# A change to a kernel

A Trainium2 kernel in Tile. Each change is traced through the code before it is run; then its result is given, and at the end why.

## The inputs

From the reference program:

~~~python
D_MODEL = 1024
BATCH = 1
SEQ = 1024
DEPTH = 1
CHUNK = 64
M_HEADS = 4
M_HEAD_DIM = D_MODEL // M_HEADS
M_WIDTH = M_HEADS * M_HEAD_DIM
CONV_K = 4
SGU_BLOCK = 128
SGU_GROUPS = 4
SGU_WIDTH = D_MODEL
SGU_GROUP_DIM = SGU_WIDTH // SGU_GROUPS
D_FF = 2816
PROJ_SIZES = (M_WIDTH, M_WIDTH, M_WIDTH, M_WIDTH, M_HEADS, M_HEADS, 2 * SGU_WIDTH, D_MODEL, D_MODEL)
N_PROJ = 4 * M_WIDTH + 2 * M_HEADS + 2 * SGU_WIDTH + 2 * D_MODEL
RMS_EPS = 1e-6
LN_EPS = 1e-5
kernel_name = "hybrid_mlstm_sgu_macaron_block"
_drawn_inputs = setup_inputs
def setup_inputs(seed: int = 0) -> dict:
    key = jax.random.key(seed)
    ks = jax.random.split(key, 20)
    L = DEPTH
    def nrm(k, shape, scale):
        return jax.random.normal(k, shape, jnp.float32) * scale
    return {
        'x': nrm(ks[0], (BATCH, SEQ, D_MODEL), 1.0),
        'ffn1_norm_g': 1.0 + nrm(ks[1], (L, D_MODEL), 0.05),
        'ffn1_w_in': nrm(ks[2], (L, D_MODEL, 2 * D_FF), D_MODEL ** -0.5),
        'ffn1_w_out': nrm(ks[3], (L, D_FF, D_MODEL), D_FF ** -0.5),
        'mix_norm_g': 1.0 + nrm(ks[4], (L, D_MODEL), 0.05),
        'w_mix_in': nrm(ks[5], (L, D_MODEL, N_PROJ), D_MODEL ** -0.5),
        'mlstm_conv_w': nrm(ks[6], (L, CONV_K, 2 * M_WIDTH), CONV_K ** -0.5),
        'mlstm_conv_b': nrm(ks[7], (L, 2 * M_WIDTH), 0.01),
        'mlstm_b_igate': nrm(ks[8], (L, M_HEADS), 0.1),
        'mlstm_b_fgate': jnp.linspace(3.0, 6.0, M_HEADS, dtype=jnp.float32) + nrm(ks[9], (L, M_HEADS), 0.1),
        'mlstm_head_norm_g': 1.0 + nrm(ks[10], (L, M_WIDTH), 0.05),
        'sgu_norm_g': 1.0 + nrm(ks[11], (L, SGU_WIDTH), 0.05),
        'sgu_norm_b': nrm(ks[12], (L, SGU_WIDTH), 0.01),
        'sgu_w_s': nrm(ks[13], (L, SGU_GROUPS, SGU_BLOCK, SGU_BLOCK), SGU_BLOCK ** -0.5),
        'sgu_b_s': 1.0 + nrm(ks[14], (L, SGU_GROUPS, SGU_BLOCK), 0.1),
        'w_mix_out': nrm(ks[15], (L, D_MODEL, D_MODEL), D_MODEL ** -0.5),
        'ffn2_norm_g': 1.0 + nrm(ks[16], (L, D_MODEL), 0.05),
        'ffn2_w_in': nrm(ks[17], (L, D_MODEL, 2 * D_FF), D_MODEL ** -0.5),
        'ffn2_w_out': nrm(ks[18], (L, D_FF, D_MODEL), D_FF ** -0.5),
        'final_norm_g': 1.0 + nrm(ks[19], (D_MODEL,), 0.05),
    }
def setup_inputs(seed=0):
    import zlib
    import numpy as np
    out = dict(_drawn_inputs(seed))
    spreads = {}
    factors = {'mlstm_conv_b': 8.0,
     'mlstm_b_igate': 64.0,
     'mlstm_head_norm_g': 4.565,
     'sgu_norm_g': 4.238,
     'sgu_norm_b': 31.478,
     'ffn2_norm_g': 3.236,
     'sgu_b_s': 2.774}
    for name, (base, spread) in spreads.items():
        noise = np.random.default_rng([zlib.crc32(name.encode()), seed]).standard_normal(out[name].shape)
        drawn = base * np.exp(spread * noise) if base else spread * noise
        out[name] = __import__('jax').numpy.asarray(drawn.astype(out[name].dtype))
    for name, factor in factors.items():
        out[name] = (out[name] * factor).astype(out[name].dtype)
    return out
~~~

## The kernel

This version passes the check below. Parts that the changes do not touch are left out, as marked.

~~~python
from contextlib import ExitStack
import concourse.bass as bass
import concourse.tile as tile
from concourse import mybir
from concourse.masks import make_identity
from concourse._compat import with_exitstack
F32 = mybir.dt.float32
F32R = mybir.dt.float32r
AF = mybir.ActivationFunctionType
ALU = mybir.AluOpType
P = 128
S = 1024
D = 1024
# ... lines 14 to 20 stand in the diff
NC = NH // CK
RMS_EPS = 1e-6
LN_EPS = 1e-5
@with_exitstack
def block_body(ctx, tc, x, ffn1_norm_g, ffn1_w_in, ffn1_w_out, mix_norm_g, w_mix_in, mlstm_conv_w,
               mlstm_conv_b, mlstm_b_igate, mlstm_b_fgate, mlstm_head_norm_g, sgu_norm_g, sgu_norm_b,
               sgu_w_s, sgu_b_s, w_mix_out, ffn2_norm_g, ffn2_w_in, ffn2_w_out, final_norm_g, out):
    nc = tc.nc
    V, A, PE, G = nc.vector, nc.scalar, nc.tensor, nc.gpsimd
    x = x[0]
# ... lines 31 to 37 stand in the diff
    psum = {}
    def open_psum(stack, n, **bufs):
        for tag, b in bufs.items():
            psum[tag] = stack.enter_context(
                tc.tile_pool(name=f"{tag}{n}", bufs=b, space=bass.MemoryType.PSUM, reuse_waits="tile"))
# ... lines 43 to 49 stand in the diff
        return bank("ml")
    def load_tokens(h):
        ts = []
        for t in range(4):
            xt = bigp.tile([P, D], F32, tag="big", name="xtok")
            nc.sync.dma_start(out=xt, in_=x[h * NH + t * P:h * NH + (t + 1) * P, :])
            ts.append(xt)
        return ts
    tok = [load_tokens(0), None]
    warm = cst.tile([P, 1], F32, name="warm")
    G.memset(warm, 1.0)
    A.activation(out=warm, in_=warm, func=AF.Sqrt)
    ident = cst.tile([P, P], F32, name="ident")
    make_identity(nc, ident)
    ones = cst.tile([P, P], F32, name="ones")
    G.memset(ones, 1.0)
    rows = t512()[:, 0:P]
    at = 0
    col = {}
    for nm, src in (("g1", ffn1_norm_g), ("gm", mix_norm_g), ("g2", ffn2_norm_g), ("hg", mlstm_head_norm_g),
                    ("sg", sgu_norm_g), ("sb", sgu_norm_b), ("cb", mlstm_conv_b)):
        n = src.shape[-1] // P
        nc.sync.dma_start(out=rows[at:at + n, :], in_=src[0].rearrange("(a p) -> a p", p=P))
        col[nm] = at
        at += n
    for j in range(4):
        nc.sync.dma_start(out=rows[at:at + 16, :], in_=mlstm_conv_w[0, j].rearrange("(a p) -> a p", p=P))
        col["cw%d" % j] = at
        at += 16
    pt = psm()
    PE.transpose(out=pt[:, 0:P], in_=rows, identity=ident)
    par = cst.tile([P, P], F32, name="par")
# ... lines 82 to 88 stand in the diff
        raw = rawp.tile([P, n, nc_], F32, tag="raw", name="raw")
        rs = slice(ks[0] * P, (ks[0] + n) * P)
        nc.sync.dma_start(out=raw[:, 0:n, 0:2 * P],
                          in_=w_rows[rs, c0:c0 + 2 * P].rearrange("(k p) c -> p k c", p=P))
# ... lines 93 to 103 stand in the diff
        if todo:
            todo.pop(0)()
    def feature_pair(w_rows, c0, act, tag, kgroups=((0, 1, 2, 3), (4, 5, 6, 7)), ready=None, ts=slice(0, NH)):
        banks = [None, None]
        last = kgroups[-1][-1]
        first = kgroups[0][0]
        for ks in kgroups:
            w = ready.pop(0) if ready else load_unit(w_rows, ks, c0)
            for j in range(2):
                if banks[j] is None:
                    banks[j] = bank(tag)[:, ts]
                for i, k in enumerate(ks):
                    for pi, (a, b) in enumerate(PROD):
                        PE.matmul(out=banks[j], lhsT=w[:, a, i, j * P:(j + 1) * P], rhs=act[k][:, b, ts],
                                  start=(k == first and pi == 0), stop=(k == last and pi == 2))
        return banks
    def token_pair(w_rows, c0, act):
        banks = [None, None]
        for u, ks in enumerate(((0, 1, 2, 3), (4, 5, 6, 7))):
            w = load_unit(w_rows, ks, c0)
            for t in range(4):
                if banks[t // 2] is None:
                    banks[t // 2] = bank("mm")
                o = banks[t // 2][:, (t % 2) * 2 * P:(t % 2 + 1) * 2 * P]
                for i, k in enumerate(ks):
                    for pi, (a, b) in enumerate(PROD):
                        PE.matmul(out=o, lhsT=act[k][:, b, t * P:(t + 1) * P], rhs=w[:, a, i, :],
                                  start=(t % 2 == 0 and k == 0 and pi == 0),
                                  stop=(t % 2 == 1 and k == 7 and pi == 2), skip_group_check=True)
        return banks
    def token_pair_wide(w_rows, c0, extra, act):
        ws = [load_unit(w_rows, ks, c0, extra) for ks in ((0, 1, 2), (3, 4, 5), (6, 7))]
# ... lines 136 to 145 left out
    def split(src, dst):
        A.copy(out=dst[:, 0, :], in_=src)
        V.tensor_tensor(out=dst[:, 1, :], in0=src, in1=dst[:, 0, :].bitcast(F32), op=ALU.subtract)
    def newton(v, r, pool, n):
        t = pool.tile([P, n], F32, tag=f"nw{n}", name="nw")
        V.tensor_tensor(out=t, in0=r, in1=r, op=ALU.mult)
        V.tensor_tensor(out=t, in0=t, in1=v, op=ALU.mult)
        V.tensor_scalar(out=t, in0=t, scalar1=-0.5, scalar2=1.5, op0=ALU.mult, op1=ALU.add)
        V.tensor_tensor(out=r, in0=r, in1=t, op=ALU.mult)
    def split2(src, dst):
        A.copy(out=dst[:, 0], in_=src)
        V.tensor_tensor(out=dst[:, 1], in0=src, in1=dst[:, 0].bitcast(F32), op=ALU.subtract)
    class Stats:
        def __init__(self, n=4):
            self.acc, self.n = None, n
        def add(self, src):
            if self.acc is None:
                self.acc = sp.tile([P, NH], F32, tag="acc", name="acc", bufs=1)[:, 0:self.n * P]
                A.activation(out=self.acc, in_=src, func=AF.Square)
            else:
                sq = t512()[:, 0:self.n * P]
                A.activation(out=sq, in_=src, func=AF.Square)
                V.tensor_tensor(out=self.acc, in0=self.acc, in1=sq, op=ALU.add)
        def rstd(self):
            ps, n = psm(), self.n
            for t in range(n):
                PE.matmul(out=ps[:, t:t + 1], lhsT=self.acc[:, t * P:(t + 1) * P], rhs=ones[:, 0:1],
                          start=(t == 0), stop=(t == n - 1), skip_group_check=True)
            v = sp.tile([P, n], F32, tag=f"var{n}", name="var")
            V.tensor_scalar(out=v, in0=ps[:, 0:n], scalar1=1.0 / D, scalar2=RMS_EPS, op0=ALU.mult, op1=ALU.add)
            r = sp.tile([P, n], F32, tag=f"rstd{n}", name="rstd")
            A.activation(out=r, in_=v, func=AF.Sqrt)
            V.reciprocal(out=r, in_=r)
            newton(v, r, sp, n)
            return r
        def bcast(self):
            r = self.rstd()
            dg = t512()
            for t in range(4):
                V.tensor_scalar(out=dg[:, t * P:(t + 1) * P], in0=ident, scalar1=r[:, t:t + 1], scalar2=None,
# ... lines 186 to 192 stand in the diff
        res = [bigp.tile([P, 2, NH], F32R, tag="big", name="xn") for _ in range(KT)]
        def one(d):
            src = srcs[d]() if callable(srcs[d]) else srcs[d]
            t = t512()
            V.scalar_tensor_tensor(out=t, in0=src, scalar=pc(gname, d), in1=bc, op0=ALU.mult, op1=ALU.mult)
            split(t, res[d])
        for d in range(KT):
            if later:
                todo.append(lambda d=d: one(d))
# ... lines 202 to 272 stand in the diff
        Mp = pool("Mp", 8)
        qp = pool("qp", 1)
        xrp = pool("xrp", 2)
        prp = pool("prp", 2)
# ... lines 277 to 282 stand in the diff
        G.memset(v.bitcast(F32), 0.0)
        G.memset(v.bitcast(F32)[:, 0, :, HD:HD + 1], 1.0)
        halo = c1.tile([P, 16, 3], F32, name="halo")
        G.memset(halo, 0.0)
        Cst = [c1.tile([P, 2, HD + 2], F32, name=f"C{h}") for h in range(HEADS)]
        def gates(gT):
            f = gT[:, :, 4:8]
            sm = lambda n: ss.tile([P, NC, 4], F32, tag=n, name=n)
            u, z, z2, hh, mn = sm("u"), sm("z"), sm("z2"), sm("hh"), sm("mn")
            V.scalar_tensor_tensor(out=u, in0=f, scalar=-1.0, in1=f, op0=ALU.mult, op1=ALU.max)
            A.activation(out=u, in_=u, func=AF.Exp, scale=-1.0)
            V.tensor_scalar(out=z, in0=u, scalar1=2.0, scalar2=None, op0=ALU.add)
            V.reciprocal(out=z, in_=z)
            V.tensor_tensor(out=z, in0=z, in1=u, op=ALU.mult)
            V.tensor_tensor(out=z2, in0=z, in1=z, op=ALU.mult)
            V.tensor_scalar(out=hh, in0=z2, scalar1=1.0 / 13.0, scalar2=None, op0=ALU.mult)
            for n in (11.0, 9.0, 7.0, 5.0, 3.0):
                V.scalar_tensor_tensor(out=hh, in0=hh, scalar=1.0 / n, in1=z2, op0=ALU.add, op1=ALU.mult)
            V.scalar_tensor_tensor(out=hh, in0=hh, scalar=1.0, in1=z, op0=ALU.add, op1=ALU.mult)
            V.tensor_scalar(out=mn, in0=f, scalar1=0.0, scalar2=None, op0=ALU.min)
            V.scalar_tensor_tensor(out=mn, in0=hh, scalar=-2.0, in1=mn, op0=ALU.mult, op1=ALU.add)
            pl = psm()
            for c in range(NC):
                PE.transpose(out=pl[0:4, c * P:(c + 1) * P], in_=mn[:, c, :], identity=ident)
            lf = t512()
            A.copy(out=lf[0:4, :], in_=pl[0:4, :])
            pi_ = psm()
            for c in range(NC):
                PE.transpose(out=pi_[0:4, c * P:(c + 1) * P], in_=gT[:, c, 0:4], identity=ident)
# ... lines 312 to 350 left out
        def rsqrt(v, n, eps, scale=1.0):
            a = ss.tile([P, n], F32, tag=f"rs{n}", name="rs")
# ... lines 353 to 358 left out
        def sgu_v(xn):
            gz = [bigp.tile([P, D], F32, tag="big", name="gz") for _ in range(4)]
            stt = ss.tile([P, 4, 4, 6], F32, tag="stt", name="stt", bufs=1)
            gT = ss.tile([P, NC, 8], F32, tag="gT", name="gT")
            for c in range(4):
# ... lines 364 to 367 left out
                for t in range(4):
                    if c == 0:
                        V.tensor_tensor(out=gT[:, t, :], in0=b[t][:, 2 * P:2 * P + 8], in1=bif, op=ALU.add)
                        src = b[t][:, 0:2 * P]
                    else:
                        src = b[t // 2][:, (t % 2) * 2 * P:(t % 2 + 1) * 2 * P]
                    dst = gz[t][:, c * 2 * P:(c + 1) * 2 * P]
# ... lines 375 to 386 left out
        def sgu_mix(gz):
            Ms = []
            for ct in range(KT):
                ps = psm()
# ... lines 391 to 426 left out
        def mlstm(h, half, q, k, v, gt):
            rd, tk = gt
            bc = mbp.tile([P, 2, NH], F32, tag="mbc", name="mbc")
# ... lines 430 to 509 left out
            rs = rsqrt(vr, NC, LN_EPS)
# ... lines 511 to 515 left out
        def fillers(h, xn, Ms):
            Gt = []
            b = feature_pair(wmi, CO + h * HD, xn, "mm")
            for j in range(2):
                g = gp.tile([P, NH], F32, tag="G", name="G")
                A.activation(out=g, in_=b[j], func=AF.Sigmoid)
                Gt.append(g)
            for cb, fn in ((CGM, AF.Sigmoid), (CU, AF.Gelu), (CGS, AF.Sigmoid)):
                b = feature_pair(wmi, cb + h * HD, xn, "mm")
                for j in range(2):
                    t = t512()
                    A.activation(out=t, in_=b[j], func=fn)
                    dst = Gt[j] if cb == CGM else Ms[2 * h + j]
                    V.tensor_tensor(out=dst, in0=dst, in1=t, op=ALU.mult)
            return Gt
        def merge(h, num, Gt, Ms):
            for j in range(2):
                ph = psm()
                for c in range(NC):
                    PE.transpose(out=ph[:, c * P:(c + 1) * P], in_=num[:, c, j * P:(j + 1) * P], identity=ident)
                t = t512()
                V.scalar_tensor_tensor(out=t, in0=ph, scalar=pc("hg", 2 * h + j), in1=Gt[j], op0=ALU.mult, op1=ALU.mult)
                V.tensor_tensor(out=Ms[2 * h + j], in0=Ms[2 * h + j], in1=t, op=ALU.add)
        def mix_out(half, Ms):
            mh = []
            for ct in range(KT):
                mt = bigp.tile([P, 2, NH], F32R, tag="big", name="mh")
                split(Ms[ct], mt)
                mh.append(mt)
            st = Stats()
            for d in range(0, KT, 2):
# ... lines 547 to 572 stand in the diff
                num = mlstm(h, half, *cur, gt)
                Gt = fillers(h, xn, Ms)
                merge(h, num, Gt, Ms)
                if h + 1 < HEADS:
                    cur = qkv(h + 1, xn)
                if h == 0:
# ... lines 579 to 610 stand in the diff
                V.tensor_scalar(out=v, in0=v, scalar1=1.0 / D, scalar2=RMS_EPS, op0=ALU.mult, op1=ALU.add)
                r = sp.tile([P, 1], F32, tag="r1", name="r1", bufs=4)
                A.activation(out=r, in_=v, func=AF.Sqrt)
# ... lines 614 to 707 stand in the diff
_OUTS = [((1, 1024, 1024), 'float32')]
def kernel(**inputs):
    import numpy as _np
    import concourse.bacc as _bacc
    import concourse.tile as _tile
    from concourse import mybir as _mybir
    from concourse.bass_utils import run_bass_kernel_spmd as _run
    nc = _bacc.Bacc("TRN2", target_bir_lowering=False, num_devices=1)
    arrays, args = {}, []
    for name in _INS:
        a = _np.ascontiguousarray(inputs[name])
        arrays[f"in_{name}_dram"] = a
        args.append(nc.dram_tensor(f"in_{name}_dram", a.shape, _mybir.dt.from_np(a.dtype), kind="ExternalInput").ap())
    for i, (shape, dtype) in enumerate(_OUTS):
        args.append(nc.dram_tensor(f"out_{i}_dram", shape, _mybir.dt.from_np(_np.dtype(dtype)), kind="ExternalOutput").ap())
# ... lines 723 to 726 left out
~~~

## The check

Each version is built for the chip and then run in the instruction-level simulator with its race detector on. The run must end, and the outputs must be finite and agree with the reference within bounds. A version can fail by a data race, a semaphore race, a deadlock, NaN or inf, wrong values, a read of memory that it has not written, or a refusal by the build. The simulator fills memory that was never written with NaN and refuses most reads of bytes that still belong to an earlier tile. Tile gives a tile its slot at its first write; tiles of one tag take their slots in the order in which the code first writes them, while other ready work may be reordered; a deadlock over slots is found when the kernel is built.

## Change 1, to the kernel above

~~~diff
--- before.py
+++ after.py
@@ -14,7 +14,9 @@
 NH = 512
 KT = D // P
 DFF = 2816
-BLOCKS = [(0, 8), (8, 8), (16, 6)]
+NF = DFF // P
+BLOCKS = [(0, 3), (3, 3), (6, 3), (9, 3), (12, 3), (15, 3), (18, 2), (20, 2)]
+AHEAD = 5
 HEADS = 4
 HD = 256
 CK = 128
@@ -31,7 +33,6 @@
     out = out[0]
     cst = ctx.enter_context(tc.tile_pool(name="cst", bufs=1))
     rawp = ctx.enter_context(tc.tile_pool(name="rawp", bufs=3))
-    wp = ctx.enter_context(tc.tile_pool(name="wp", bufs=3))
     bigp = ctx.enter_context(tc.tile_pool(name="bigp", bufs=16))
     tp = ctx.enter_context(tc.tile_pool(name="tp", bufs=5))
     sp = ctx.enter_context(tc.tile_pool(name="sp", bufs=2))
@@ -43,7 +44,7 @@
     def bank(tag):
         return psum[tag].tile([P, NH], F32, tag=tag, name=tag)
     f1 = ExitStack()
-    open_psum(f1, 1, mm=3, po=3, ml=2)
+    open_psum(f1, 1, mm=6, ml=2)
     def t512():
         return tp.tile([P, NH], F32, tag="t512", name="t512")
     def psm():
@@ -82,7 +83,7 @@
     V.tensor_copy(out=par, in_=pt[:, 0:P])
     def pc(nm, i):
         return par[:, col[nm] + i:col[nm] + i + 1]
-    xd = [[tc.dram_tile([P, KT, NH], F32, name=f"xd{s}{h}") for h in range(2)] for s in range(2)]
+    xd = [[[tc.dram_tile([P, NH], F32, name=f"xd{s}{h}{d}") for d in range(KT)] for h in range(2)] for s in range(3)]
     def load_unit(w_rows, ks, c0, extra=None):
         n = len(ks)
         nc_ = 2 * P if extra is None else 2 * P + extra[1]
@@ -93,11 +94,12 @@
         if extra is not None:
             nc.sync.dma_start(out=raw[:, 0:n, 2 * P:nc_],
                               in_=w_rows[rs, extra[0]:extra[0] + extra[1]].rearrange("(k p) c -> p k c", p=P))
-        w = wp.tile([P, 2, n, nc_], F32R, tag="w", name="w")
+        w = wpool[0].tile([P, 2, n, nc_], F32R, tag="w", name="w")
         A.copy(out=w[:, 0, 0:n, :], in_=raw[:, 0:n, :])
         V.tensor_tensor(out=w[:, 1, 0:n, :], in0=raw[:, 0:n, :], in1=w[:, 0, 0:n, :].bitcast(F32),
                         op=ALU.subtract)
         return w
+    wpool = [None]
     PROD = ((0, 0), (0, 1), (1, 0))
     todo = []
     def spread():
@@ -186,7 +188,7 @@
                                 op0=ALU.mult)
             ps = psm()
             PE.matmul(out=ps, lhsT=ones, rhs=dg, start=True, stop=True)
-            bc = sp.tile([P, NH], F32, tag="bc", name="bc", bufs=1)
+            bc = sp.tile([P, NH], F32, tag="bc", name="bc", bufs=2)
             A.copy(out=bc, in_=ps)
             return bc
     def normed(srcs, gname, bc, later=False):
@@ -202,71 +204,193 @@
             else:
                 one(d)
         return res
-    def ffn_in(w_in, f0, xn, hp, ready=None):
-        gb = feature_pair(w_in, f0 * P, xn, "mm", ready=ready)
-        sg = []
-        for j in range(2):
-            t = t512()
-            A.activation(out=t, in_=gb[j], func=AF.Silu)
-            sg.append(t)
-        ub = feature_pair(w_in, DFF + f0 * P, xn, "mm")
-        hs = []
-        for j in range(2):
-            hf = t512()
-            V.tensor_tensor(out=hf, in0=sg[j], in1=ub[j], op=ALU.mult)
-            h = hp.tile([P, 2, NH], F32R, tag="h", name="h")
-            split(hf, h)
-            hs.append(h)
-        return hs
-    def ffn(w_in, w_out, xn, xs, hp, final, hooks={}, ready=None, parts=1):
-        for bi, (f0, n) in enumerate(BLOCKS):
-            hs = []
-            for f in range(f0, f0 + n, 2):
-                hs += ffn_in(w_in, f, xn, hp, ready if f == 0 else None)
+    def evens(src):
+        return src[:, :, 0, :], src[:, :, 1, :]
+    class Ffn:
+        def __init__(self, stack, n, w_in, w_out):
+            pool = lambda nm, b: stack.enter_context(tc.tile_pool(name=nm + n, bufs=b, reuse_waits="tile"))
+            self.tx, self.hp, self.wp, self.sp_ = pool("tx", 12), pool("hp", 6), pool("fw", 4), pool("fs", 3)
+            self.cp = pool("cp", 6)
+            self.w_in, self.w_out = w_in, w_out
+            self.B = {}
+            self.early = {}
+        def c512(self):
+            return self.cp.tile([P, NH], F32, tag="c", name="c")
+        def raw(self, f, d, both):
+            r = rawp.tile([P, 4, 2, P], F32, tag="raw", name="raw")
+            rs = slice(d * NH, (d + 1) * NH)
+            for j in range(2 if both else 1):
+                nc.sync.dma_start(out=r[:, :, j, :], in_=self.w_in[rs, j * DFF + f * P:j * DFF + (f + 1) * P]
+                                  .rearrange("(k p) c -> p k c", p=P))
+            return r
+        def unit(self, src, n=4):
+            w = self.wp.tile([P, 2, n, P], F32R, tag="fw", name="fw")
+            A.copy(out=w[:, 0], in_=src)
+            V.tensor_tensor(out=w[:, 1], in0=src, in1=w[:, 0].bitcast(F32), op=ALU.subtract)
+            return w
+        def prod(self, bank, w, b, start, stop):
+            for i in range(4):
+                for pi, (x, y) in enumerate(PROD):
+                    PE.matmul(out=bank, lhsT=w[:, x, i, :], rhs=self.B[b][i][:, y, :],
+                              start=(start and i == 0 and pi == 0), stop=(stop and i == 3 and pi == 2),
+                              skip_group_check=True)
+        def combine(self, a, b, op):
+            s = self.sp_.tile([P, 4, P], F32, tag="s", name="s")
+            V.tensor_tensor(out=s, in0=a, in1=b, op=op)
+            return s
+        def first_product(self, f):
+            e = self.hp.tile([P, 2, NH], F32, tag="h", name="early")
+            r1, r2 = self.raw(f, 0, False), self.raw(f, 1, False)
+            w1, w2 = self.unit(r1[:, :, 0, :]), self.unit(r2[:, :, 0, :])
+            a = bank("mm")
+            self.prod(a, w1, "11", True, False)
+            A.copy(out=e[:, 0, :], in_=a)
+            self.prod(a, w2, "21", False, True)
+            A.activation(out=e[:, 1, :], in_=a, func=AF.Silu)
+            self.early[f] = e
+        def group(self, f):
+            r1, r2 = self.raw(f, 0, True), self.raw(f, 1, True)
+            a11, a21 = evens(r1)
+            a12, a22 = evens(r2)
+            e = self.early.pop(f, None)
+            if e is None:
+                w = self.unit(a11)
+                a = bank("mm")
+                self.prod(a, w, "11", True, False)
+                p1 = self.c512()
+                A.copy(out=p1, in_=a)
+            else:
+                p1 = e[:, 0, :]
+            s1 = self.combine(a21, a22, ALU.add)
+            s2 = self.combine(s1, a11, ALU.subtract)
+            w = self.unit(s2)
+            b = bank("mm")
+            self.prod(b, w, "t2", True, True)
+            u2 = self.c512()
+            V.tensor_tensor(out=u2, in0=b, in1=p1, op=ALU.add)
+            if e is None:
+                w = self.unit(a12)
+                self.prod(a, w, "21", False, True)
+                sg1 = self.c512()
+                A.activation(out=sg1, in_=a, func=AF.Silu)
+            else:
+                sg1 = e[:, 1, :]
+            yield
+            s3 = self.combine(a11, a21, ALU.subtract)
+            w = self.unit(s3)
+            b = bank("mm")
+            self.prod(b, w, "t3", True, True)
+            u3 = self.c512()
+            V.tensor_tensor(out=u3, in0=b, in1=u2, op=ALU.add)
+            w = self.unit(s1)
+            d = bank("mm")
+            self.prod(d, w, "t1", True, False)
+            c22 = self.c512()
+            V.tensor_tensor(out=c22, in0=d, in1=u3, op=ALU.add)
+            w = self.unit(a22)
+            b = bank("mm")
+            self.prod(b, w, "t4", True, True)
+            V.tensor_tensor(out=u3, in0=b, in1=u3, op=ALU.add)
+            h1 = self.hp.tile([P, 2, NH], F32R, tag="h", name="h")
+            V.tensor_tensor(out=u3, in0=u3, in1=sg1, op=ALU.mult)
+            split(u3, h1)
+            s4 = self.combine(a12, s2, ALU.subtract)
+            w = self.unit(s4)
+            self.prod(d, w, "22", False, True)
+            V.tensor_tensor(out=u2, in0=d, in1=u2, op=ALU.add)
+            A.activation(out=u2, in_=u2, func=AF.Silu)
+            h2 = self.hp.tile([P, 2, NH], F32R, tag="h", name="h")
+            V.tensor_tensor(out=c22, in0=c22, in1=u2, op=ALU.mult)
+            split(c22, h2)
+            self.hs.append((h1, h2))
+            yield
+        def down(self, f0, n, hs, src, dst):
+            for d in range(0, KT, 2):
+                raw = rawp.tile([P, n, 2 * P], F32, tag="raw", name="raw")
+                nc.sync.dma_start(out=raw, in_=self.w_out[f0 * P:(f0 + n) * P, d * P:(d + 2) * P]
+                                  .rearrange("(k p) c -> p k c", p=P))
+                for j in range(2):
+                    w = self.unit(raw[:, :, j * P:(j + 1) * P], n)
+                    for t in range(2):
+                        xt = self.c512()
+                        G.dma_start(out=xt, in_=src[t][d + j])
+                        o = self.down_mm(w, n, [h[t] for h in hs], slice(0, NH))
+                        V.scalar_tensor_tensor(out=xt, in0=o, scalar=0.5, in1=xt, op0=ALU.mult, op1=ALU.add)
+                        G.dma_start(out=dst[t][d + j], in_=xt)
                 spread()
-                spread()
-            if bi in hooks:
-                hooks[bi]()
-            last = bi == len(BLOCKS) - 1
-            np_ = parts if last else 1
-            kg = tuple(tuple(range(a, min(a + 4, n))) for a in range(0, n, 4))
-            for part in range(np_):
-                ts = slice(part * NH // np_, (part + 1) * NH // np_)
-                for d in range(0, KT, 2):
-                    ob = feature_pair(w_out[f0 * P:(f0 + n) * P, :], d * P, hs, "po", kg, ts=ts)
+        def down_mm(self, w, n, hs, ts):
+            o = bank("mm")[:, ts]
+            for i in range(n):
+                for pi, (x, y) in enumerate(PROD):
+                    PE.matmul(out=o, lhsT=w[:, x, i, :], rhs=hs[i][:, y, ts], start=(i == 0 and pi == 0),
+                              stop=(i == n - 1 and pi == 2))
+            return o
+        def last(self, f0, n, hs, src, final, parts, hook):
+            ws = []
+            for d in range(0, KT, 2):
+                raw = rawp.tile([P, n, 2 * P], F32, tag="raw", name="raw")
+                nc.sync.dma_start(out=raw, in_=self.w_out[f0 * P:(f0 + n) * P, d * P:(d + 2) * P]
+                                  .rearrange("(k p) c -> p k c", p=P))
+                for j in range(2):
+                    w = self.tx.tile([P, 2, n, P], F32R, tag="tx", name="wl")
+                    A.copy(out=w[:, 0], in_=raw[:, :, j * P:(j + 1) * P])
+                    V.tensor_tensor(out=w[:, 1], in0=raw[:, :, j * P:(j + 1) * P], in1=w[:, 0].bitcast(F32),
+                                    op=ALU.subtract)
+                    ws.append(w)
+            for t in range(2):
+                xl = []
+                for part in range(parts[t]):
+                    ts = slice(part * NH // parts[t], (part + 1) * NH // parts[t])
+                    for d in range(KT):
+                        if part == 0:
+                            if d % 2 == 0:
+                                xl.append(self.tx.tile([P, 2, NH], F32, tag="tx", name="xl"))
+                            G.dma_start(out=xl[-1][:, d % 2, :], in_=src[t][d])
+                        o = self.down_mm(ws[d], n, [h[t] for h in hs], ts)
+                        xt = xl[d // 2][:, d % 2, ts]
+                        V.scalar_tensor_tensor(out=xt, in0=o, scalar=0.5, in1=xt, op0=ALU.mult, op1=ALU.add)
+                        final(t, d, part, xt)
+                        spread()
+                hook(t, [xl[d // 2][:, d % 2, :] for d in range(KT)])
+        def run(self, src, final, parts, hook):
+            self.hs = []
+            blocks = list(BLOCKS)
+            pend = None
+            for bi, (f0, n) in enumerate(blocks):
+                for f in range(f0, f0 + n):
+                    g = self.group(f)
+                    next(g)
+                    if pend is not None:
+                        self.down(*pend)
+                        pend = None
+                    next(g)
                     spread()
-                    for j in range(2):
-                        xt = xs[d + j][:, ts]
-                        V.scalar_tensor_tensor(out=xt, in0=ob[j], scalar=0.5, in1=xt, op0=ALU.mult, op1=ALU.add)
-                        if last:
-                            final(d + j, part, xt)
+                hs, self.hs = self.hs, []
+                if bi < len(blocks) - 1:
+                    pend = (f0, n, hs, src if bi == 0 else xd[2], xd[2])
+                else:
+                    self.last(f0, n, hs, xd[2], final, parts, hook)
+        def operands(self, i, get):
+            b12, b22 = get(0, i, 1), get(1, i, 1)
+            def put(key, src):
+                pool, tag = (self.tx, "tx") if key in ("t1", "t2", "t3") else (bigp, "big")
+                t = pool.tile([P, 2, NH], F32R, tag=tag, name="b")
+                split(src, t)
+                self.B.setdefault(key, []).append(t)
+            t3 = self.c512()
+            V.tensor_tensor(out=t3, in0=b22, in1=b12, op=ALU.subtract)
+            put("t3", t3)
+            b11 = get(0, i, 0)
+            V.tensor_tensor(out=b12, in0=b12, in1=b11, op=ALU.subtract)
+            put("t1", b12)
+            V.tensor_tensor(out=t3, in0=b22, in1=b12, op=ALU.subtract)
+            put("t2", t3)
+            b21 = get(1, i, 0)
+            V.tensor_tensor(out=b21, in0=b21, in1=t3, op=ALU.subtract)
+            put("22", b22)
+            put("t4", b21)
     wmi = w_mix_in[0]
     CQ, CK_, CV, CO, CI, CU, CZV, CGM, CGS = 0, 1024, 2048, 3072, 4096, 4104, 5128, 6152, 7176
-    wsT = cst.tile([P, 4, P], F32, name="wsT")
-    t1 = cst.tile([P, KT, P], F32, name="t1")
-    future = cst.tile([P, P], F32, name="future")
-    bif = cst.tile([P, 8], F32, name="bif")
-    nc.sync.dma_start(out=bif[:, 0:4], in_=mlstm_b_igate[0].partition_broadcast(P))
-    nc.sync.dma_start(out=bif[:, 4:8], in_=mlstm_b_fgate[0].partition_broadcast(P))
-    def setup():
-        wraw = t512()
-        nc.sync.dma_start(out=wraw.rearrange("p (g s) -> p g s", g=4), in_=sgu_w_s[0].rearrange("g t s -> t g s"))
-        ps = psm()
-        for g in range(4):
-            PE.transpose(out=ps[:, g * P:(g + 1) * P], in_=wraw[:, g * P:(g + 1) * P], identity=ident)
-        V.tensor_copy(out=wsT.rearrange("p g t -> p (g t)"), in_=ps)
-        G.memset(wsT[64:P, :, 0:64], 0.0)
-        bsb = t512()
-        nc.sync.dma_start(out=bsb, in_=sgu_b_s[0].rearrange("g t -> (g t)").partition_broadcast(P))
-        ps = psm()
-        PE.matmul(out=ps, lhsT=ones, rhs=wsT.rearrange("p g t -> p (g t)"), start=True, stop=True)
-        for ct in range(KT):
-            g = ct // 2
-            V.scalar_tensor_tensor(out=t1[:, ct, :], in0=ps[:, g * P:(g + 1) * P], scalar=pc("sb", ct),
-                                   in1=bsb[:, g * P:(g + 1) * P], op0=ALU.mult, op1=ALU.add)
-        G.memset(future, 0.0)
-        G.affine_select(out=future, in_=future, compare_op=ALU.is_ge, fill=1e30, base=0, pattern=[[1, P]],
-                        channel_multiplier=-1)
     def mix(mx, xnm):
         pool = lambda n, b: mx.enter_context(tc.tile_pool(name=n, bufs=b, reuse_waits="tile"))
         c1 = pool("mc", 1)
@@ -277,6 +401,32 @@
         mbp = pool("mbp", 1)
         gp = pool("gp", 2)
         ss = pool("ss", 1)
+        wpool[0] = pool("wp", 3)
+        wsT = c1.tile([P, 4, P], F32, name="wsT")
+        t1 = c1.tile([P, KT, P], F32, name="t1")
+        future = c1.tile([P, P], F32, name="future")
+        bif = c1.tile([P, 8], F32, name="bif")
+        nc.sync.dma_start(out=bif[:, 0:4], in_=mlstm_b_igate[0].partition_broadcast(P))
+        nc.sync.dma_start(out=bif[:, 4:8], in_=mlstm_b_fgate[0].partition_broadcast(P))
+        def setup():
+            wraw = t512()
+            nc.sync.dma_start(out=wraw.rearrange("p (g s) -> p g s", g=4), in_=sgu_w_s[0].rearrange("g t s -> t g s"))
+            ps = psm()
+            for g in range(4):
+                PE.transpose(out=ps[:, g * P:(g + 1) * P], in_=wraw[:, g * P:(g + 1) * P], identity=ident)
+            V.tensor_copy(out=wsT.rearrange("p g t -> p (g t)"), in_=ps)
+            G.memset(wsT[64:P, :, 0:64], 0.0)
+            bsb = t512()
+            nc.sync.dma_start(out=bsb, in_=sgu_b_s[0].rearrange("g t -> (g t)").partition_broadcast(P))
+            ps = psm()
+            PE.matmul(out=ps, lhsT=ones, rhs=wsT.rearrange("p g t -> p (g t)"), start=True, stop=True)
+            for ct in range(KT):
+                g = ct // 2
+                V.scalar_tensor_tensor(out=t1[:, ct, :], in0=ps[:, g * P:(g + 1) * P], scalar=pc("sb", ct),
+                                       in1=bsb[:, g * P:(g + 1) * P], op0=ALU.mult, op1=ALU.add)
+            G.memset(future, 0.0)
+            G.affine_select(out=future, in_=future, compare_op=ALU.is_ge, fill=1e30, base=0, pattern=[[1, P]],
+                            channel_multiplier=-1)
         mcar = c1.tile([4, 1], F32, name="mcar")
         G.memset(mcar, 0.0)
         v = c1.tile([P, 2, NC, HD + 2], F32R, name="v")
@@ -547,26 +697,28 @@
                 b = feature_pair(w_mix_out[0], d * P, mh, "po")
                 for j in range(2):
                     xr = xrp.tile([P, NH], F32, tag="xr", name="xr")
-                    nc.sync.dma_start(out=xr, in_=xd[0][half][:, d + j, :])
+                    nc.sync.dma_start(out=xr, in_=xd[0][half][d + j])
                     V.tensor_tensor(out=xr, in0=b[j], in1=xr, op=ALU.add)
-                    nc.sync.dma_start(out=xd[1][half][:, d + j, :], in_=xr)
+                    nc.sync.dma_start(out=xd[1][half][d + j], in_=xr)
                     st.add(xr)
             return st.bcast()
         def reload(dram):
             def ld(d):
                 t = xrp.tile([P, NH], F32, tag="xr", name="xr")
-                nc.sync.dma_start(out=t, in_=dram[:, d, :])
+                nc.sync.dma_start(out=t, in_=dram[d])
                 return t
             return [lambda d=d: ld(d) for d in range(KT)]
         xn2 = [None, None]
+        bcs = []
         prev = None
         for half in range(2):
             xn = xnm[half]
             if half == 0:
+                setup()
                 gz, gt = sgu_v(xn)
             cur = qkv(0, xn)
             if half == 1:
-                bc2 = mix_out(0, prev)
+                bcs.append(mix_out(0, prev))
                 gz, gt = sgu_v(xn)
             Ms = sgu_mix(gz)
             for h in range(HEADS):
@@ -579,32 +731,23 @@
                     if half == 0:
                         xnm[1] = normed(reload(xd[0][1]), "gm", xnm[1])
                     else:
-                        xn2[0] = normed(reload(xd[1][0]), "g2", bc2)
+                        xn2[0] = normed(reload(xd[1][0]), "g2", bcs[0])
             prev = Ms
-        xn2[1] = mix_out(1, prev)
-        return xn2
+        bcs.append(mix_out(1, prev))
+        return xn2[0], bcs
     with f1:
-        xp = f1.enter_context(tc.tile_pool(name="x1p", bufs=16, reuse_waits="tile"))
-        hp = f1.enter_context(tc.tile_pool(name="h1p", bufs=9, reuse_waits="tile"))
-        xs = [[], []]
-        xns = [[], []]
+        ffn1 = Ffn(f1, "1", ffn1_w_in[0], ffn1_w_out[0])
         st2 = [Stats(), Stats()]
-        def transposed(h, d):
-            ps = psm()
-            for t in range(4):
-                PE.transpose(out=ps[:, t * P:(t + 1) * P], in_=tok[h][t][:, d * P:(d + 1) * P], identity=ident)
-            xt = xp.tile([P, NH], F32, tag="x", name="x")
-            V.tensor_copy(out=xt, in_=ps)
-            xs[h].append(xt)
-            return xt
-        def first():
-            dg = sp.tile([P, NH], F32, tag="bc", name="dg", bufs=1)
-            ready = []
+        dgs = []
+        xns = []
+        xnm = [None, None]
+        def scales(h):
+            dg = sp.tile([P, NH], F32, tag="bc", name="dg", bufs=2)
             for t in range(4):
                 ssq = sp.tile([P, 2], F32, tag="ssq", name="ssq", bufs=4)
                 for i in range(2):
                     junk = t512()
-                    A.activation(out=junk, in_=tok[0][t][:, i * NH:(i + 1) * NH], func=AF.Square,
+                    A.activation(out=junk, in_=tok[h][t][:, i * NH:(i + 1) * NH], func=AF.Square,
                                  accum_out=ssq[:, i:i + 1])
                 v = sp.tile([P, 1], F32, tag="v1", name="v1", bufs=4)
                 V.tensor_tensor(out=v, in0=ssq[:, 0:1], in1=ssq[:, 1:2], op=ALU.add)
@@ -614,94 +757,101 @@
                 V.reciprocal(out=r, in_=r)
                 newton(v, r, sp, 1)
                 V.tensor_scalar(out=dg[:, t * P:(t + 1) * P], in0=ident, scalar1=r, scalar2=None, op0=ALU.mult)
-            for d in range(KT):
-                ps = bank("po" if d % 2 else "ml")
-                for t in range(4):
-                    PE.matmul(out=ps[:, t * P:(t + 1) * P], lhsT=tok[0][t][:, d * P:(d + 1) * P],
-                              rhs=dg[:, t * P:(t + 1) * P], start=(t == 0), stop=(t == 3), skip_group_check=True)
-                xt = bigp.tile([P, 2, NH], F32R, tag="big", name="xn")
-                A.activation(out=xt[:, 0, :], in_=ps, func=AF.Copy, scale=pc("g1", d))
-                V.scalar_tensor_tensor(out=xt[:, 1, :], in0=ps, scalar=pc("g1", d), in1=xt[:, 0, :].bitcast(F32),
-                                       op0=ALU.mult, op1=ALU.subtract)
-                xns[0].append(xt)
-                if d in (0, 4):
-                    ready.append(load_unit(ffn1_w_in[0], range(d, d + 4), 0))
-            for d in range(KT):
-                todo.append(lambda d=d: transposed(0, d))
-            return ready
-        def second():
-            st = Stats()
-            tok[1] = load_tokens(1)
-            def step(d):
-                st.add(transposed(1, d))
-            for d in range(KT):
-                todo.append(lambda d=d: step(d))
-            todo.append(lambda: xns[1].extend(normed(xs[1], "g1", st.bcast(), True)))
-        def fin1(h):
-            def f(d, part, xt):
-                st2[h].add(xt)
-                nc.sync.dma_start(out=xd[0][h][:, d, :], in_=xt)
-            return f
-        xnm = [None, None]
-        bcs = [None, None]
-        def third():
-            setup()
-            xnm[0] = normed(xs[0], "gm", bcs[0], True)
-        ready = first()
-        ffn(ffn1_w_in[0], ffn1_w_out[0], xns[0], xs[0], hp, fin1(0), {0: second}, ready)
-        bcs[0] = st2[0].bcast()
-        ffn(ffn1_w_in[0], ffn1_w_out[0], xns[1], xs[1], hp, fin1(1), {0: third})
-        xnm[1] = st2[1].bcast()
+            dgs.append(dg)
+        def scaled(h, d):
+            ps = psm()
+            for t in range(4):
+                PE.matmul(out=ps[:, t * P:(t + 1) * P], lhsT=tok[h][t][:, d * P:(d + 1) * P],
+                          rhs=dgs[h][:, t * P:(t + 1) * P], start=(t == 0), stop=(t == 3), skip_group_check=True)
+            return ps
+        def residual(h, d):
+            ps = psm()
+            for t in range(4):
+                PE.transpose(out=ps[:, t * P:(t + 1) * P], in_=tok[h][t][:, d * P:(d + 1) * P], identity=ident)
+            xt = t512()
+            V.tensor_copy(out=xt, in_=ps)
+            G.dma_start(out=xd[1][h][d], in_=xt)
+        def get(j, i, t):
+            b = ffn1.c512()
+            A.activation(out=b, in_=scaled(t, 4 * j + i), func=AF.Copy, scale=pc("g1", 4 * j + i))
+            return b
+        scales(0)
+        for d in range(KT):
+            ps = scaled(0, d)
+            xt = bigp.tile([P, 2, NH], F32R, tag="big", name="xn")
+            A.activation(out=xt[:, 0, :], in_=ps, func=AF.Copy, scale=pc("g1", d))
+            V.scalar_tensor_tensor(out=xt[:, 1, :], in0=ps, scalar=pc("g1", d), in1=xt[:, 0, :].bitcast(F32),
+                                   op0=ALU.mult, op1=ALU.subtract)
+            xns.append(xt)
+        ffn1.B["11"], ffn1.B["21"] = xns[:4], xns[4:]
+        tok[1] = load_tokens(1)
+        ffn1.first_product(0)
+        scales(1)
+        for i in range(4):
+            ffn1.first_product(i + 1)
+            for d in (2 * i, 2 * i + 1):
+                residual(0, d)
+                residual(1, d)
+            ffn1.operands(i, get)
+        def fin1(t, d, part, xt):
+            st2[t].add(xt)
+            G.dma_start(out=xd[0][t][d], in_=xt)
+        def hook1(t, xs):
+            if t == 0:
+                xnm[0] = normed(xs, "gm", st2[0].bcast(), True)
+            else:
+                while todo:
+                    spread()
+                xnm[1] = st2[1].bcast()
+        ffn1.run(xd[1], fin1, (1, 1), hook1)
     with ExitStack() as mx:
         open_psum(mx, 2, mm=3, po=2, ml=3)
-        xn2 = mix(mx, xnm)
+        xn2, bcs = mix(mx, xnm)
     with ExitStack() as f2:
-        open_psum(f2, 3, mm=3, po=3, ml=2)
-        xp = f2.enter_context(tc.tile_pool(name="x2p", bufs=16, reuse_waits="tile"))
-        hp = f2.enter_context(tc.tile_pool(name="h2p", bufs=9, reuse_waits="tile"))
-        xs = [[], []]
-        for h in range(2):
-            for d in range(KT):
-                xt = xp.tile([P, NH], F32, tag="x", name="x")
-                nc.sync.dma_start(out=xt, in_=xd[1][h][:, d, :])
-                xs[h].append(xt)
-        def fourth():
-            xn2[1] = normed(xs[1], "g2", xn2[1], True)
-        fg = []
-        def fifth():
-            fg.append(bigp.tile([P, D], F32, tag="big", name="fg"))
-            nc.sync.dma_start(out=fg[0], in_=final_norm_g.partition_broadcast(P))
-        def fin2(h, parts):
-            n = 4 // parts
-            sts = [Stats(n) for _ in range(parts)]
-            ys = []
-            def f(d, part, xt):
-                sts[part].add(xt)
-                ps = psm()
+        open_psum(f2, 3, mm=6, ml=2)
+        ffn2 = Ffn(f2, "2", ffn2_w_in[0], ffn2_w_out[0])
+        ffn2.B["11"], ffn2.B["21"] = xn2[:4], xn2[4:]
+        def get2(j, i, t):
+            b = ffn2.c512()
+            d = 4 * j + i
+            G.dma_start(out=b, in_=xd[1][t][d])
+            V.scalar_tensor_tensor(out=b, in0=b, scalar=pc("g2", d), in1=bcs[t], op0=ALU.mult, op1=ALU.mult)
+            return b
+        ffn2.first_product(0)
+        for i in range(4):
+            ffn2.first_product(i + 1)
+            ffn2.operands(i, get2)
+        PARTS = (1, 2)
+        sts = [[Stats(4 // p) for _ in range(p)] for p in PARTS]
+        fg = bigp.tile([P, D], F32, tag="big", name="fg")
+        nc.sync.dma_start(out=fg, in_=final_norm_g.partition_broadcast(P))
+        ys = []
+        def fin2(h, d, part, xt):
+            n = 4 // PARTS[h]
+            sts[h][part].add(xt)
+            ps = psm()
+            for t in range(n):
+                PE.transpose(out=ps[:, t * P:(t + 1) * P], in_=xt[:, t * P:(t + 1) * P], identity=ident)
+            if d % 2 == 0:
+                ys.append(bigp.tile([P, n, 2 * P], F32, tag="big", name="y"))
+            V.tensor_tensor(out=ys[-1][:, :, (d % 2) * P:(d % 2 + 1) * P],
+                            in0=ps[:, 0:n * P].rearrange("p (t c) -> p t c", c=P),
+                            in1=fg[:, None, d * P:(d + 1) * P].to_broadcast([P, n, P]), op=ALU.mult)
+            if d < KT - 1:
+                return
+            r = sts[h][part].rstd()
+            t0 = h * NH + part * n * P
+            ov = out[t0:t0 + n * P, :].rearrange("(t p) c -> p t c", p=P)
+            for i in range(4):
+                y = ys.pop(0)
                 for t in range(n):
-                    PE.transpose(out=ps[:, t * P:(t + 1) * P], in_=xt[:, t * P:(t + 1) * P], identity=ident)
-                if d % 2 == 0:
-                    ys.append(bigp.tile([P, n, 2 * P], F32, tag="big", name="y"))
-                V.tensor_tensor(out=ys[-1][:, :, (d % 2) * P:(d % 2 + 1) * P],
-                                in0=ps[:, 0:n * P].rearrange("p (t c) -> p t c", c=P),
-                                in1=fg[0][:, None, d * P:(d + 1) * P].to_broadcast([P, n, P]), op=ALU.mult)
-                if d < KT - 1:
-                    return
-                r = sts[part].rstd()
-                t0 = h * NH + part * n * P
-                ov = out[t0:t0 + n * P, :].rearrange("(t p) c -> p t c", p=P)
-                for i in range(4):
-                    y = ys.pop(0)
-                    for t in range(n):
-                        if t == n - 1:
-                            A.activation(out=y[:, t, :], in_=y[:, t, :], func=AF.Copy, scale=r[:, t:t + 1])
-                        else:
-                            V.tensor_scalar(out=y[:, t, :], in0=y[:, t, :], scalar1=r[:, t:t + 1], scalar2=None,
-                                            op0=ALU.mult)
-                    nc.sync.dma_start(out=ov[:, :, i * 2 * P:(i + 1) * 2 * P], in_=y)
-            return f
-        ffn(ffn2_w_in[0], ffn2_w_out[0], xn2[0], xs[0], hp, fin2(0, 1), {0: fourth, 2: fifth})
-        ffn(ffn2_w_in[0], ffn2_w_out[0], xn2[1], xs[1], hp, fin2(1, 2), parts=2)
+                    if t == n - 1:
+                        A.activation(out=y[:, t, :], in_=y[:, t, :], func=AF.Copy, scale=r[:, t:t + 1])
+                    else:
+                        V.tensor_scalar(out=y[:, t, :], in0=y[:, t, :], scalar1=r[:, t:t + 1], scalar2=None,
+                                        op0=ALU.mult)
+                nc.sync.dma_start(out=ov[:, :, i * 2 * P:(i + 1) * 2 * P], in_=y)
+        ffn2.run(xd[1], fin2, PARTS, lambda t, xs: None)
 _INS = ['x', 'ffn1_norm_g', 'ffn1_w_in', 'ffn1_w_out', 'mix_norm_g', 'w_mix_in', 'mlstm_conv_w', 'mlstm_conv_b',
         'mlstm_b_igate', 'mlstm_b_fgate', 'mlstm_head_norm_g', 'sgu_norm_g', 'sgu_norm_b', 'sgu_w_s', 'sgu_b_s',
         'w_mix_out', 'ffn2_norm_g', 'ffn2_w_in', 'ffn2_w_out', 'final_norm_g']
~~~

### Trace

1. Hunks in order.
 - Constants: BLOCKS becomes eight blocks of 3,3,3,3,3,3,2,2; AHEAD=5 is added.
 - `wp` leaves the outer stack; PSUM for ffn becomes mm=6, ml=2.
 - `xd` becomes 3 x 2 x 8 DRAM tiles of [P, NH]; `load_unit` takes `wpool[0]`; `bc` gets 2 buffers.
 - `Ffn` replaces `ffn`: pools tx 12, hp 6, fw 4, fs 3, cp 6; methods `first_product`, `group`, `down`, `last`, `run`, `operands`.
 - `wsT`, `t1`, `future`, `bif`, `setup` and `wp` move into `mix`.
 - `mix_out` and `reload` index `xd[..][half][d]`; `mix` returns `xn2[0], bcs`.
 - The ffn1 driver uses tok tiles (tag "big"), `scales`, `scaled`, `residual`, `get`, `operands`; the ffn2 driver uses `get2`, `fin2` with PARTS=(1,2).

2. Space in the ffn phase, per partition. bigp 16 x 4096 = 65536; tx 49152; hp 24576; fw 16384; fs 3 x 2048 = 6144; cp 6 x 2048 = 12288; rawp 3 x 4096 = 12288; tp 10240; acc 2048; bc 4096. These sum to 202752. Small `sp` tiles at 32 B come to about 832, and cst (ident, ones, par, warm) to 1568. The total is about 205152 against about 208 KiB, so it fits. In `mix` only `bc` grows, by 2048; the moved tiles and `wp` are a relocation. That total cannot be formed, because part of the pools is left out.

3. Is the product scheme right? `operands` forms t3 = b22-b12, t1 = b12-b11, t2 = b22-t1, and b21-t2 for "t4". `group` forms s1 = a21+a22, s2 = s1-a11, s3 = a11-a21, s4 = a12-s2. Then u2 = p1 + s2·t2 and u3 = u2 + s3·t3. The four results are a11·b11 + a12·b21 (`sg1` path), u3 + a22·t4 (gets `sg1`), u3 + s1·t1 (c22) and u2 + s1·t1 + s4·b22.
 Here the rows of `w_in` index k halves and its columns gate/up, while in `get(j, i, t)` j is the k half and t the token half. Gate for t=0 is w(k0,gate)·x(k0,t0) + w(k1,gate)·x(k1,t0): `r1` is k half 0 and "11" is k half 0 of token half 0, and `first_product` uses r1's gate with "11" and r2's gate with "21". So transposed, a = [[r1 gate, r2 gate],[r1 up, r2 up]], and `evens(r1)` giving a11, a21 agrees. This is the Winograd form, so the arithmetic closes.

4. Who first writes each buffer? `xd[1]` is written by `residual` for both halves and d = 0..7 before `run`. `xd[2]` is written by `down` at bi=0 and read from bi=1. `xd[0]` is written by `fin1` before `reload`. `self.B` keys "t1","t2","t3","22","t4" come from `operands` before `run`. No read comes before a write in code order.

5. Slots of tag "big" in the ffn1 driver: 16. `tok = [load_tokens(0), None]` takes 4. The loop `xt = bigp.tile([P, 2, NH], F32R, tag="big", name="xn")` takes 8, kept in `B["11"]` and `B["21"]`. `tok[1] = load_tokens(1)` takes 4. That is 16 of 16.
 When do they free? The xn tiles are read by `group` for f >= 5 (and in `first_product` for f = 0..4), so not before `run`. Each tok tile holds all 1024 columns and is read by `scaled` and `residual` for every d; the last reads are `residual(h, 7)` and `get(1, 3, ..)`, in trip i=3.

6. Question: does trip i=0 need a seventeenth "big" tile? In `operands`, keys "t1","t2","t3" go to tx, but `put("22", b22)` and `put("t4", b21)` take `(bigp, "big")`. So at i=0 the split into "22" has no slot until some tok tile is released at i=3. That is survivable only if the work of i=1, 2 and 3 can run ahead of the blocked splits.

7. Running ahead, counted on tag "c" (6 slots). Each `operands` call first-writes b12, b22, t3, b11, b21 in that order.
 - i=0: b22 is the source of the blocked "22" split and b21 that of the blocked "t4" split. b12, t3 and b11 free. Held: 2.
 - i=1: b12, b22, t3, b11 bring it to 6; b11 frees after `in0=b12, in1=b11`; b21 takes its slot; b12 and t3 free. Held: 4 (b22, b21 of both trips).
 - i=2: b12 and b22 bring it to 6. `t3 = self.c512()` finds none, and b11, b21 of i=2 and all of i=3 stand after it in the tag's order.

8. Could the tok reads of i=3 happen without a "c" slot? `scaled` writes a `psm()` bank, released only when `A.activation(out=b, ...)` copies it into a "c" tile. Tag ml has 2 banks. The `scaled` banks for b11 and b21 of i=2 wait on "c" tiles, so both ml banks are held. `residual(0, 6)` and `scaled` of i=3 also take `psm()`, after them in the tag's order, so they cannot start.
 The ring is: "22" of i=0 waits for a tok slot, tok waits for i=3 reads, those wait for ml banks, those for "c" slots, and those for the "22" and "t4" splits. No printed line breaks it.

9. Tag "h", 6 slots, as a second place. `first_product` runs for f=0..4, so five early tiles sit there. Block 0 needs six h tiles (f=0,1,2) alive until `self.down(*pend)` in the middle of `group(3)`, while early 3 and early 4 are still held: 8 wanted of 6. Early 3's last read is `in1=sg1` in the second half of `group(3)`, whose `u3` stands behind the sixteen `xt` "c" tiles of `down`, and `down` needs the h tiles of f=2. That is a second ring, independent of the first.

10. Remaining places. `last` puts 8 `wl` and 4 `xl` in tx's 12 slots. At t=1 of ffn1 the 13th tile needs a `wl` slot; `down_mm` for d=0 needs no `xl`, so `wl[0]` frees first and this closes. In ffn2 with two parts the `wl` tiles stay, but the t=0 `xl` tiles free after `fin2`, with no deferred reader. `acc` has one buffer, and each `rstd` precedes the next `Stats` first write.

11. Operand legality. The Trainium skill's PSUM page bars DMA and GpSimd from PSUM; every `G.dma_start` goes between an SBUF tile and a DRAM tile. `V.tensor_tensor(out=u2, in0=b, in1=p1, ...)` has one PSUM input, within that page's limit of one for VectorE. `self.prod(a, w2, "21", False, True)` goes on after a ScalarE read of the partial sum, which that page allows when synchronised.

12. Weighing. The "big"/"c"/"ml" ring is met first, in the ffn1 prologue at trip i=2, on every schedule, since the counts do not depend on timing. The "h" ring would follow. The forecast is a deadlock over slots, found while the kernel is built.

Verdict before the run: it deadlocks (chance of passing: 4 in 100).

### Result

The version deadlocked.

~~~text
DeadlockException: Deadlock detected!
Tile b_535 (needed by I-536, InstTensorCopy from kernel.py::149) is waiting for a slot of tag 'big' of pool 'bigp' (bufs=16); all of that tag's slots are held by xn_249, xn_257, xn_265, xn_273, xn_281, xn_289, xn_297, xn_305, xtok_308, xtok_310, xtok_312, xtok_314, xtok_76, xtok_78, xtok_80, xtok_82.
Tile c_743 (needed by I-744, InstTensorTensor from kernel.py::381) is waiting for a slot of tag 'c' (without tag= or offset=, a tile's tag is its name) of pool 'cp1' (bufs=6); all of that tag's slots are held by c_500, c_527, c_618, c_645, c_729, c_736.
Tile ml_815 (needed by I-816, InstMatmult from kernel.py::770) is waiting for a slot of tag 'ml' (without tag= or offset=, a tile's tag is its name) of pool 'ml1' (bufs=2); all of that tag's slots are held by ml_749, ml_764.
Tile s_1033 (needed by I-1034, InstTensorTensor from kernel.py::239) is waiting for a slot of tag 's' (without tag= or offset=, a tile's tag is its name) of pool 'fs1' (bufs=3); all of that tag's slots are held by s_1011, s_1013, s_982.
Tile fw_984 (needed by I-985, InstTensorCopy from kernel.py::228) is waiting for a slot of tag 'fw' (without tag= or offset=, a tile's tag is its name) of pool 'fw1' (bufs=4); all of that tag's slots are held by fw_905, fw_925, fw_943, fw_961.
Tile raw_1118 (needed by I-1119, InstDMACopy from kernel.py::223) is waiting for a slot of tag 'raw' (without tag= or offset=, a tile's tag is its name) of pool 'rawp' (bufs=3); all of that tag's slots are held by raw_1005, raw_1008, raw_1115.
If the tiles on a line above must be live at the same time, raise bufs= for their tag or give some of them another tag.
  line 873, in kernel: with _tile.TileContext(nc) as tc:
~~~

## Trying a fix

Steps 6 to 8 found it: `b_535` faces eight `xn` and eight `xtok` in 16, `c_743` six held, `ml_815` two. Scaled values now leave the tok tiles before `operands`; scratch `xd[0]` holds them. Step 9's ring needs at most three early tiles, in both drivers.

~~~diff
--- before.py
+++ after.py
@@ -17,5 +17,5 @@
 NF = DFF // P
 BLOCKS = [(0, 3), (3, 3), (6, 3), (9, 3), (12, 3), (15, 3), (18, 2), (20, 2)]
-AHEAD = 5
+AHEAD = 3
 HEADS = 4
 HD = 256
@@ -772,7 +772,10 @@
             V.tensor_copy(out=xt, in_=ps)
             G.dma_start(out=xd[1][h][d], in_=xt)
+            xg = t512()
+            A.activation(out=xg, in_=scaled(h, d), func=AF.Copy, scale=pc("g1", d))
+            G.dma_start(out=xd[0][h][d], in_=xg)
         def get(j, i, t):
             b = ffn1.c512()
-            A.activation(out=b, in_=scaled(t, 4 * j + i), func=AF.Copy, scale=pc("g1", 4 * j + i))
+            G.dma_start(out=b, in_=xd[0][t][4 * j + i])
             return b
         scales(0)
@@ -789,8 +792,10 @@
         scales(1)
         for i in range(4):
-            ffn1.first_product(i + 1)
+            if i + 1 < AHEAD:
+                ffn1.first_product(i + 1)
             for d in (2 * i, 2 * i + 1):
                 residual(0, d)
                 residual(1, d)
+        for i in range(4):
             ffn1.operands(i, get)
         def fin1(t, d, part, xt):
@@ -820,5 +825,6 @@
         ffn2.first_product(0)
         for i in range(4):
-            ffn2.first_product(i + 1)
+            if i + 1 < AHEAD:
+                ffn2.first_product(i + 1)
             ffn2.operands(i, get2)
         PARTS = (1, 2)
~~~

All tok reads now end before the first `operands`, so eight "big" slots free for "22" and "t4" without any "c" tile. With three early tiles, block 0 peaks at six "h" tiles. No SBUF is added; `xd[0]` is read before `fin1` rewrites it. What remains open is the space in `mix`, whose pools are partly left out, and the rounding of the product scheme; neither count nor order seems against it. Chance of passing: 77 in 100.

The patched version passed the check.

The run confirms that neither slot ring stops the build and that the values agree; the patched version was not run on a chip. The patch cures the fault: token reads end before `operands`. It gives up the early products of f=3 and 4, and the interleaving of token reads with `operands`, and adds a DRAM round trip through `xd[0]`. No run kept the five early products together with the other lines of the patch, so step 9's ring is recounted, not proven.

## Why change 1 failed

The deciding rule comes from the check's text: tiles of one tag are first written in code order, so a blocked trip keeps its temporaries and later trips queue behind them. Before the change, the second half's `transposed` steps wrote to `x1p`, and all eight stood in `todo` ahead of `normed`, so the token tiles' last reads came before that half's new "big" tiles. No early product shared the tag "h".

On a chip. The build stops while the instructions are being ordered, so no program exists and nothing reaches a chip.

The trace in hindsight. Steps 5 to 8 decided the case, and their counts agree with the message. The first result settles that ring alone.

The "h" ring of step 9 is not in the message. Recounted, it stands at six "h" tiles: `down` puts 4 x 2 x 2 = 16 `xt` tiles ahead of the `u3` of `group(3)`, whose read would release early 3. The patched version leaves the six slots and makes three early products, so `group(2)` consumes the last one. Step 2's total recounts to 205152, and the patch adds nothing to it. The pass shows that `mix`, whose total could not be formed, fits as well.

To carry over. When a prologue turns one set of tiles into another under the same full tag, find the trip of each source tile's last read and check that it comes before the first new tile needs the slot; if not, count how many temporaries the blocked trips retain against their own tags' bufs.
